# A change to a kernel

A Trainium2 kernel in raw Bass. Each change is traced through the code before it is run; then its result is given, and at the end why.

## The inputs

From the reference program:

~~~python
D_MODEL = 1024
BATCH = 1
SEQ = 1024
DEPTH = 1
HEAD_DIM = 64
N_SB_HEADS = 8
N_FOX_HEADS = 8
D_SB = N_SB_HEADS * HEAD_DIM
D_FOX = N_FOX_HEADS * HEAD_DIM
D_MIX = D_SB + D_FOX
D_IN = 3 * D_SB + 3 * D_FOX + D_MIX + N_FOX_HEADS
Q_BLOCK = 128
EPS = 1e-6
kernel_name = "hybrid_stickbreaking_fox_adaln"
_drawn_inputs = setup_inputs
def setup_inputs(seed: int = 0) -> dict:
    key = jax.random.key(seed)
    ks = jax.random.split(key, 12)
    x = jax.random.normal(ks[0], (BATCH, SEQ, D_MODEL), jnp.float32)
    c = jax.random.normal(ks[1], (BATCH, D_MODEL), jnp.float32)
    w_ada = jax.random.normal(ks[2], (DEPTH, D_MODEL, 3 * D_MODEL), jnp.float32) * (0.1 * D_MODEL ** -0.5)
    b_ada = jax.random.normal(ks[3], (DEPTH, 3 * D_MODEL), jnp.float32) * 0.02
    g_norm = 1.0 + 0.02 * jax.random.normal(ks[4], (DEPTH, D_MODEL), jnp.float32)
    w_in = jax.random.normal(ks[5], (DEPTH, D_MODEL, D_IN), jnp.float32) * (D_MODEL ** -0.5)
    b_f = (jnp.linspace(1.0, 6.0, N_FOX_HEADS, dtype=jnp.float32)[None, :]
           + 0.1 * jax.random.normal(ks[6], (DEPTH, N_FOX_HEADS), jnp.float32))
    g_grp = 1.0 + 0.02 * jax.random.normal(ks[7], (DEPTH, D_MIX), jnp.float32)
    w_out = jax.random.normal(ks[8], (DEPTH, D_MIX, D_MODEL), jnp.float32) * (D_MIX ** -0.5)
    g_final = 1.0 + 0.02 * jax.random.normal(ks[9], (D_MODEL,), jnp.float32)
    return {"x": x, "c": c, "w_ada": w_ada, "b_ada": b_ada, "g_norm": g_norm,
            "w_in": w_in, "b_f": b_f, "g_grp": g_grp, "w_out": w_out, "g_final": g_final}
def setup_inputs(seed=0):
    import zlib
    import numpy as np
    out = dict(_drawn_inputs(seed))
    spreads = {}
    factors = {'g_norm': 3.303, 'g_grp': 5.587, 'g_final': 2.848}
    for name, (base, spread) in spreads.items():
        noise = np.random.default_rng([zlib.crc32(name.encode()), seed]).standard_normal(out[name].shape)
        drawn = base * np.exp(spread * noise) if base else spread * noise
        out[name] = __import__('jax').numpy.asarray(drawn.astype(out[name].dtype))
    for name, factor in factors.items():
        out[name] = (out[name] * factor).astype(out[name].dtype)
    return out
~~~

## The kernel

This version passes the check below. Parts that the changes do not touch are left out, as marked.

~~~python
from contextlib import ExitStack
import numpy as np
import concourse.bass as bass
from concourse import mybir
def hybrid_trunk_kernel(nc, x, c, w_ada_t, b_ada_cols, g_norm_cols, w_in, b_f_col, g_grp_cols, w_out, g_final,
                        identity, out):
    fp32 = mybir.dt.float32
    fp32r = mybir.dt.float32r
    bf16 = mybir.dt.bfloat16
    ALU = mybir.AluOpType
    ACT = mybir.ActivationFunctionType
    P = 128
    SEQ, D = x.shape
    HD = 64
    DC = D // P
    TB = SEQ // P
    HALF = 512
    NHALF = SEQ // HALF
    N_TYPE = 512
    PAIRS = 2 * N_TYPE // P
    STEPS = 2 * TB
    UNITS = PAIRS * STEPS
    GROUPS = UNITS // 2
    EPS = 1e-6
    MASKED = -1e30
    SCALE = HD ** -0.5
    LOWEST = -3e38
    def is_sb(g):
        return (g // STEPS) % 2 == 0
    def unit(g):
        return g // STEPS, (g % STEPS) // TB, g % TB
    def pieces(g):
        n = (g % TB + 1) * P
        return [(a, min(a + HALF, n)) for a in range(0, n, HALF)]
    def tgroups(g):
        n = g % TB + 1
        return [(a, min(a + 4, n)) for a in range(0, n, 4)]
    def numbered(events):
        return {e: i + 1 for i, e in enumerate(events)}
# ... lines 40 to 45 left out
    N_FIRST = 4
# ... lines 47 to 50 left out
    def w_columns(p, kind):
        t, j = p % 2, p // 2
        if kind == "f":
            return w_in[:, 8 * N_TYPE:8 * N_TYPE + 8], 8
        base = 6 * N_TYPE + t * N_TYPE if kind == "g" else (3 * t + "qkv".index(kind)) * N_TYPE
        return w_in[:, base + P * j:base + P * (j + 1)], P
    all_units = list(range(UNITS))
    S_PIECE = numbered([(g, j) for g in all_units for j in range(len(pieces(g)))])
    SB_PIECE = numbered([(g, j) for g in all_units if is_sb(g) for j in range(len(pieces(g)))])
    FX_PIECE = numbered([(g, j) for g in all_units if not is_sb(g) for j in range(len(pieces(g)))])
    SB_UNIT = numbered([g for g in all_units if is_sb(g)])
    FX_UNIT = numbered([g for g in all_units if not is_sb(g)])
# ... lines 63 to 72 left out
    T_ITEM = numbered(t_items)
    T_HI = numbered([e for e in t_items if e[0] != "SS"])
    LO_UNITS = numbered([u for u in units if u[1] != "v"])
    Y_ORDER = [6, 0, 2, 4, 1, 3, 5, 7]
    Y_SPLIT = numbered(Y_ORDER)
    Y_AT = {1: 6, 2: 0, 3: 2, 4: 4, 5: 1, 6: 3, 8: 5}
    Y_LOADS = [0, 2, 4, 1, 3, 5]
    LAST = PAIRS - 1
    WO_FROM = 4
    OP_FROM = STEPS - TB
    x_tiles = x.rearrange("(t p) d -> t p d", p=P)
    out_tiles = out.rearrange("(t p) d -> t p d", p=P)
# ... lines 85 to 87 left out
    with ctx:
        def sb(name, shape, dt=fp32):
            return ctx.enter_context(nc.sbuf_tensor(name, shape, dt))
        def sem(name):
            return ctx.enter_context(nc.semaphore(name))
        y_dram = nc.dram_tensor("y_scratch", (PAIRS, P, SEQ), fp32, kind="Internal").ap()
        c_dram = nc.dram_tensor("forget_scratch", (8, SEQ), fp32, kind="Internal").ap()
        sb_dram = nc.dram_tensor("sb_out_scratch", (TB, P, D), fp32, kind="Internal").ap()
        gate_dram = nc.dram_tensor("gate_scratch", (1, D), fp32, kind="Internal").ap()
# ... lines 97 to 103 left out
        pt_hi = sb("pt_hi", [P, TB, 2 * P], fp32r)
        pt_lo = sb("pt_lo", [P, TB, 2 * P], fp32r)
        work = sb("work", [P, 9, SEQ])
        U = [work[:, 0, :], work[:, 1, :]]
        R = [work[:, 2, :], work[:, 3, :]]
        CUM = [work[:, 4, :], work[:, 5, :]]
        VT = work[:, 6, :]
        O_T = work[:, 7, :]
        G_T = work[:, 8, :]
# ... lines 113 to 124 left out
        ss_x = small[:, 72:80]
# ... lines 126 to 131 left out
        row_max = small[:, 164:168]
        neg_max = small[:, 168:170]
        row_sum = small[:, 170:172]
        row_inv = small[:, 172:174]
        bf_neg = small[0:8, 174:175]
        psum = ctx.enter_context(nc.psum_tensor("psum", [P, 8, 512], fp32))
        PROJ = [psum[:, 0, :], psum[:, 1, :]]
        SCORE = [psum[:, 2, :], psum[:, 3, :], psum[:, 4, :]]
        TRANS = [psum[:, 5, :], psum[:, 6, :]]
        OUT = psum[:, 7, :]
# ... lines 142 to 150 left out
        s_rv = sem("s_rv")
# ... lines 152 to 180 left out
        s_thi = sem("s_thi")
        s_tfree = sem("s_tfree")
        s_pv = sem("s_pv")
        s_pvs = sem("s_pvs")
        s_pvd = sem("s_pvd")
        s_y = sem("s_y")
        s_sq = sem("s_sq")
        s_yst = sem("s_yst")
        s_yld = [sem(f"s_yld{i}") for i in range(4)]
        s_yhi = sem("s_yhi")
        s_ylo = sem("s_ylo")
        s_zst = sem("s_zst")
        s_zld = [sem(f"s_zld{i}") for i in range(2)]
        s_wg = [sem(f"s_wg{i}") for i in range(4)]
        s_id = sem("s_id")
        s_gate = sem("s_gate")
        s_gst = sem("s_gst")
        s_row = sem("s_row")
        s_op = sem("s_op")
        s_osb = sem("s_osb")
        s_ofx = sem("s_ofx")
        s_gated = sem("s_gated")
        s_fin = sem("s_fin")
        s_fsq = sem("s_fsq")
        s_done = sem("s_done")
        s_xr = [sem(f"s_xr{i}") for i in range(2)]
        s_store = [sem(f"s_store{i}") for i in range(2)]
        block = ctx.enter_context(nc.Block())
        XBANK = [0, 1, 2, 3, 4, 5, 6, 7]
        def x_piece_bank(n):
            return XBANK[n] if n < 8 else XBANK[2 + (n - 8) % 6]
        def w_slot(b):
            return b % 2
        def y_parts(m):
            kind, j = m % 2, m // 2
            if kind == 0 and j < 3:
                flat = stacks[:, 0, :, :, :].rearrange("p h s n -> p (h s) n")
                return flat[:, 2 * j, :], flat[:, 2 * j + 1, :]
            if kind == 0:
                flat = v_stack[:, 0, :, :, :].rearrange("p h b n -> p h (b n)")
                return flat[:, 0, :], flat[:, 1, :]
            if j < 2:
                return tuple(w[:, j].rearrange("p c n -> p (c n)") for w in (w_hi, w_lo))
            return stacks[:, 1, j - 2, 0, :], stacks[:, 1, j - 2, 1, :]
        WA_SLOT = [6, 7, 8, 5]
        @block.sync
        def _(sp):
            sp.dma_start(CUM[0], c[0:1, :].partition_broadcast(P)).then_inc(s_c, 16)
            for t in range(4):
                sp.dma_start(work[:, t, :], x_tiles[t]).then_inc(s_x[t], 16)
            def load_w(b):
                p, kind = blocks[b]
                src, n = w_columns(p, kind)
                if b >= 1:
                    sp.wait_ge(s_wlo, b)
                sp.dma_start(w_raw[:, :, 0:n], src.rearrange("(c p) n -> p c n", p=P)).then_inc(s_wraw, 16)
            def load_wo(m):
                sp.wait_ge(s_wlo, len(blocks) + m)
                sp.dma_start(w_raw[:].rearrange("p c n -> p (c n)"), wo_tiles[m]).then_inc(s_wraw, 16)
            for n in range(2 * DC):
                if n == 3:
                    sp.wait_ge(s_cact, 1)
                if n >= 4:
                    sp.wait_ge(s_ada, n - 3)
                sp.dma_start(work[:, WA_SLOT[n % 4], :], ada_tiles[n]).then_inc(s_wa[n % 4], 16)
                if n == 3 or n == 7:
                    load_w(n // 4)
            sp.wait_ge(s_xt, DC)
            for t in range(4):
                sp.dma_start(work[:, t, :], x_tiles[4 + t]).then_inc(s_x[t], 16)
            load_w(2)
            def load_gate(n):
                sp.dma_start(work[:, n % 4, :], ada_tiles[2 * DC + n]).then_inc(s_wg[n % 4], 16)
            sp.wait_ge(s_xt, 2 * DC)
            for n in range(4):
                load_gate(n)
            load_w(3)
            for n in range(4, DC):
                sp.wait_ge(s_ada, 2 * DC + n - 3)
                load_gate(n)
            load_w(N_FIRST)
            sp.wait_ge(s_gate, 1)
            sp.dma_start(gate_dram.rearrange("a (b p) -> p (a b)", p=P), a_cols,
                         allow_slow_non_contiguous=True).then_inc(s_gst, 16)
            sp.wait_ge(s_f, 4)
            sp.dma_start(c_dram, CUM[0][0:8, :]).then_inc(s_cum, 16)
            def store_sb(t):
                sp.wait_ge(s_osb, t + 1)
                sp.dma_start(sb_dram[t], VT).then_inc(s_zst, 16)
            def load_y(k):
                if k == 0:
                    sp.wait_ge(s_prob, LAST * STEPS)
                if k >= 2:
                    sp.wait_ge(s_ylo, Y_SPLIT[Y_LOADS[k - 2]])
                sp.wait_ge(s_yst, 16 * (LAST - 1))
                sp.dma_start(R[k % 2], y_dram[Y_LOADS[k]]).then_inc(s_yld[k % 2], 16)
            for g in range(UNITS):
                p, i = g // STEPS, g % STEPS
                b = N_FIRST + 4 * p + i // 4 + 1
                if i % 4 == 0 and b < len(blocks):
                    load_w(b)
                if p == LAST:
                    if i == 0:
                        load_y(0)
                        load_y(1)
                    if 4 <= i < 8:
                        load_y(i - 2)
                    if WO_FROM <= i < WO_FROM + DC:
                        load_wo(i - WO_FROM)
                    if i > OP_FROM:
                        store_sb(i - OP_FROM - 1)
                if i == 2 and 1 <= p < LAST:
                    sp.wait_ge(s_y, p)
                    sp.dma_start(y_dram[p - 1], G_T).then_inc(s_yst, 16)
                if i == 3 and p % 2 == 0:
                    sp.wait_ge(s_cum, 16)
                    if p >= 2:
                        sp.wait_ge(s_logit, FX_PIECE[p * STEPS - 1, 1])
                    for a in range(2):
                        sp.dma_start(CUM[a], c_dram[p + a:p + a + 1, :].partition_broadcast(P)).then_inc(s_cumb, 16)
            store_sb(TB - 1)
            sp.wait_ge(s_logit, FX_PIECE[UNITS - 1, 1])
            sp.wait_ge(s_gst, 16)
            sp.dma_start(CUM[0], gate_dram[0:1, :].partition_broadcast(P)).then_inc(s_row, 16)
            sp.dma_start(CUM[1], g_final[0:1, :].partition_broadcast(P)).then_inc(s_row, 16)
            sp.wait_ge(s_t, T_ITEM["T", UNITS - 1, 1])
            sp.wait_ge(s_zst, 16 * TB)
            for t in range(TB):
                if t >= 2:
                    sp.wait_ge(s_fin, t - 1)
                sp.dma_start(U[t % 2], sb_dram[t]).then_inc(s_zld[t % 2], 16)
                if t == 0:
                    sp.wait_ge(s_sq, PAIRS)
                    sp.wait_ge(s_ylo, PAIRS)
                sp.dma_start(work[:, 7 + t % 2, :], x_tiles[t]).then_inc(s_xr[t % 2], 16)
                if t >= 1:
                    sp.wait_ge(s_done, t)
                    sp.dma_start(out_tiles[t - 1], R[(t - 1) % 2]).then_inc(s_store[(t - 1) % 2], 16)
            sp.wait_ge(s_done, TB)
            sp.dma_start(out_tiles[TB - 1], R[(TB - 1) % 2]).then_inc(s_store[(TB - 1) % 2], 16)
            for slot in range(2):
                sp.wait_ge(s_store[slot], 16 * TB // 2)
        @block.gpsimd
        def _(pool):
            nc.gpsimd.memset(mask_f[:], 0.0).then_inc(s_mask, 1)
            pool.wait_ge(s_mask, 1)
            nc.gpsimd.affine_select(out=mask_f[:, 0, :], in_=mask_f[:, 0, :], compare_op=ALU.is_gt, fill=MASKED,
                                    base=0, pattern=[[-1, P]], channel_multiplier=1).then_inc(s_mask, 1)
            nc.gpsimd.affine_select(out=mask_f[:, 1, :], in_=mask_f[:, 1, :], compare_op=ALU.is_ge, fill=MASKED,
                                    base=0, pattern=[[-1, P]], channel_multiplier=1).then_inc(s_mask, 1)
            def split_w(b):
                if b >= 2:
                    pool.wait_ge(s_proj, unit_no[blocks[b - 2] + (1,)] + 1)
                pool.wait_ge(s_wraw, 16 * (b + 1))
                nc.gpsimd.tensor_scalar(w_hi[:, w_slot(b)], w_raw[:], 1.0, 1.0, ALU.mult, ALU.mult).then_inc(s_whi, 1)
                pool.wait_ge(s_whi, b + 1)
                nc.gpsimd.tensor_tensor(w_lo[:, w_slot(b)], w_raw[:], w_hi[:, w_slot(b)].bitcast(fp32),
                                        ALU.subtract).then_inc(s_wlo, 1)
            def split_wo(m):
                n = len(blocks) + m
                pool.wait_ge(s_whi, n + 1)
                raw = w_raw[:].rearrange("p c n -> p (c n)")
                nc.gpsimd.tensor_tensor(h_lo[:, m, :], raw, h_hi[:, m, :].bitcast(fp32),
                                        ALU.subtract).then_inc(s_wlo, 1)
            split_w(0)
            split_w(1)
            for n in range(2 * DC):
                pool.wait_ge(s_hf, n + 1)
                th, d = n // DC, n % DC
                cols = slice(th * HALF, (th + 1) * HALF)
                nc.gpsimd.tensor_tensor(h_lo[:, d, cols], CUM[1][:, (n % 2) * HALF:(n % 2 + 1) * HALF],
                                        h_hi[:, d, cols].bitcast(fp32), ALU.subtract).then_inc(s_hlo, 1)
            split_w(2)
            split_w(3)
            def sb_probs(g):
                n = (g % TB + 1) * P
                pool.wait_ge(s_scan, SB_UNIT[g])
                nc.gpsimd.tensor_tensor(U[g % 2][:, 0:n - 1], U[g % 2][:, 0:n - 1], R[g % 2][:, 1:n],
                                        ALU.mult).then_inc(s_prob, 1)
            def fx_probs(g):
                n = (g % TB + 1) * P
                pool.wait_ge(s_inv, FX_UNIT[g])
                nc.gpsimd.tensor_scalar(U[g % 2][:, 0:n], U[g % 2][:, 0:n], row_inv[:, g % 2:g % 2 + 1], 1.0,
                                        ALU.mult, ALU.mult).then_inc(s_prob, 1)
            def finish_pair(p):
                pool.wait_ge(s_pvd, (p + 1) * STEPS // 2)
                pool.wait_ge(s_plo, LO_UNITS[p, "g", 1])
                nc.gpsimd.tensor_tensor(G_T, G_T, O_T, ALU.mult).then_inc(s_y, 1)
                if p + 1 < PAIRS:
                    pool.wait_ge(s_t, T_ITEM["V", p + 1, 1])
                nc.gpsimd.tensor_tensor(VT, O_T, O_T, ALU.mult).then_inc(s_sq, 1)
            split_w(N_FIRST)
            sb_probs(0)
            sb_probs(1)
            for g in range(UNITS):
                p, i = g // STEPS, g % STEPS
                if i == 0 and p >= 1:
                    finish_pair(p - 1)
                if g + 1 < UNITS and not is_sb(g + 1):
                    fx_probs(g + 1)
                if g + 2 < UNITS and is_sb(g + 2):
                    sb_probs(g + 2)
                b = N_FIRST + 4 * p + i // 4 + 1
                if i % 4 == 0 and b < len(blocks):
                    split_w(b)
                if p == LAST and WO_FROM <= i < WO_FROM + DC:
                    split_wo(i - WO_FROM)
            pool.wait_ge(s_pvd, GROUPS)
            pool.wait_ge(s_zst, 16 * TB)
            nc.gpsimd.tensor_tensor(VT, O_T, O_T, ALU.mult).then_inc(s_sq, 1)
            pool.wait_ge(s_row, 32)
            for t in range(TB - 1):
                pool.wait_ge(s_ofx, t + 1)
                nc.gpsimd.tensor_tensor(R[t % 2], R[t % 2], CUM[0], ALU.mult).then_inc(s_gated, 1)
        @block.scalar
        def _(act):
            act.dma_start(ident[:], identity).then_inc(s_id, 16)
            act.dma_start(b_ada_sb, b_ada_cols).then_inc(s_const, 16)
            act.dma_start(g_norm_sb, g_norm_cols).then_inc(s_const, 16)
            act.dma_start(g_grp_sb, g_grp_cols).then_inc(s_const, 16)
            act.dma_start(b_f_sb, b_f_col).then_inc(s_const, 16)
            act.wait_ge(s_c, 16)
            nc.scalar.activation(CUM[1], CUM[0], ACT.Sigmoid).then_inc(s_csig, 1)
            def x_squares(h):
                for t in range(4 * h, 4 * h + 4):
                    act.wait_ge(s_x[t % 4], 16 * (h + 1))
                    nc.scalar.activation(h_lo[:, t % 4 + 4, :] if h == 0 else pt_hi[:, 4 * (t % 2):4 * (t % 2) + 4, :],
                                         work[:, t % 4, :] if h == 0
                                         else work[:, t % 4, :].rearrange("p (a n) -> p a n", a=4), ACT.Square,
                                         accum_out=ss_x[:, t:t + 1]).then_inc(s_ssx, 1)
                    if h == 1 and t < 6:
                        act.wait_ge(s_ssx, t + 1)
                act.wait_ge(s_rv, h + 1)
                nc.scalar.activation(rms_s[:, 4 * h:4 * h + 4], rms_v[:, 4 * h:4 * h + 4], ACT.Sqrt).then_inc(s_rs, 1)
            def h_piece(n):
                th, d = n // DC, n % DC
                act.wait_ge(s_xt, n + 1)
                nc.scalar.activation(h_hi[:, d, th * HALF:(th + 1) * HALF], psum[:, x_piece_bank(n), :],
                                     ACT.Identity, scale=a_cols[:, d:d + 1],
                                     bias=ada[:, d:d + 1]).then_inc(s_hhi, 1)
            def proj_out(u):
# ... lines 422 to 436 left out
                elif kind == "v":
                    if p >= 2:
                        act.wait_ge(s_tfree, T_ITEM["SS", p - 2, 0])
                    nc.scalar.activation(VT[:, cols], bank, ACT.Copy).then_inc(s_phi, 1)
                elif kind == "g":
                    if p == LAST:
                        act.wait_ge(s_ylo, Y_SPLIT[LAST - 1])
                    elif p >= 1:
                        act.wait_ge(s_yst, 16 * p)
                    nc.scalar.activation(G_T[:, cols], bank, ACT.Sigmoid).then_inc(s_phi, 1)
                else:
                    nc.scalar.activation(CUM[1][0:8, cols], bank[0:8, :], ACT.Abs, bias=b_f_sb).then_inc(s_phi, 1)
            def scores_out(g):
                for j, (a, e) in enumerate(pieces(g)):
                    if is_sb(g):
                        if j == 0 and g >= 2:
                            act.wait_ge(s_t, T_ITEM["T", g - 2, len(tgroups(g - 2)) - 1])
                        act.wait_ge(s_score, S_PIECE[g, j])
                        bank = SCORE[(S_PIECE[g, j] - 1) % 3][:, 0:e - a]
# ... lines 456 to 462 left out
            def values_out(q):
                a = (q // (TB // 2)) % 2
                act.wait_ge(s_pv, q + 1)
                if q >= 2:
                    act.wait_ge(s_pvd, q - 1)
                nc.scalar.activation(o_shift[a * HD:(a + 1) * HD, q % 2, :], OUT[HD:P, 0:2 * P],
                                     ACT.Copy).then_inc(s_pvs, 1)
            def vt_out(p):
                for j in range(2):
                    n = T_ITEM["V", p, j]
                    act.wait_ge(s_t, n)
                    bank = TRANS[(n - 1) % 2].rearrange("p (b d) -> p b d", d=P)
                    for a in range(2):
                        last = nc.scalar.activation(v_stack[:, p % 2, a, 4 * j:4 * j + 4, 0:HD],
                                                    bank[:, :, a * HD:(a + 1) * HD], ACT.Copy)
                    last.then_inc(s_thi, 1)
            def pt_out(g):
                for j, (a, e) in enumerate(tgroups(g)):
                    n = T_ITEM["T", g, j]
                    act.wait_ge(s_t, n)
                    if j == 0 and g % 2 == 0 and g >= 2:
                        act.wait_ge(s_pv, g // 2)
                    bank = TRANS[(n - 1) % 2][:, 0:(e - a) * P].rearrange("p (b q) -> p b q", q=P)
                    nc.scalar.activation(pt_hi[:, a:e, (g % 2) * P:(g % 2 + 1) * P], bank,
                                         ACT.Copy).then_inc(s_thi, 1)
            def final_square(t):
                act.wait_ge(s_fin, t + 1)
                nc.scalar.activation(pt_hi[:].rearrange("p a n -> p (a n)")[:, (t % 2) * D:(t % 2 + 1) * D], R[t % 2],
                                     ACT.Square, accum_out=ss_x[:, t:t + 1]).then_inc(s_fsq, 1)
                act.wait_ge(s_rv, 5 + t)
                nc.scalar.activation(row_sum[:, t % 2:t % 2 + 1], row_max[:, t % 2:t % 2 + 1],
                                     ACT.Sqrt).then_inc(s_rs, 1)
            def wo_hi(m):
                if m == 0:
                    act.wait_ge(s_proj, len(units))
                act.wait_ge(s_wraw, 16 * (len(blocks) + m + 1))
                nc.scalar.activation(h_hi[:, m, :], w_raw[:].rearrange("p c n -> p (c n)"),
                                     ACT.Copy).then_inc(s_whi, 1)
            def sb_part_out(t):
                act.wait_ge(s_op, t + 1)
                if t >= 1:
                    act.wait_ge(s_zst, 16 * t)
                nc.scalar.activation(VT.rearrange("p (a n) -> p a n", a=2), psum[:, 0:2, :], ACT.Copy,
                                     scale=rms_y[:, t:t + 1]).then_inc(s_osb, 1)
            x_squares(0)
            act.wait_ge(s_acol, 3)
            for n in range(DC):
                h_piece(n)
            x_squares(1)
# ... lines 512 to 519 left out
            act.wait_ge(s_phi, 2 * N_FIRST)
            nc.scalar.activation(CUM[1][0:8, :], CUM[1][0:8, :], ACT.Exp, scale=-1.0).then_inc(s_fa, 1)
            act.wait_ge(s_fa, 1)
            nc.scalar.activation(CUM[1][0:8, :], CUM[1][0:8, :], ACT.Ln, bias=1.0).then_inc(s_fa, 1)
            act.wait_ge(s_ada, 3 * DC)
            scores_out(0)
            scores_out(1)
            for g in range(UNITS):
# ... lines 528 to 531 left out
                if p == LAST and i == 5:
                    act.wait_ge(s_rv, 3)
                    nc.scalar.activation(rms_s[:, 0:TB], rms_v[:, 0:TB], ACT.Sqrt).then_inc(s_rs, 1)
                if p == LAST and WO_FROM <= i < WO_FROM + DC:
# ... lines 536 to 547 left out
            values_out(GROUPS - 1)
            act.wait_ge(s_rv, 4)
            nc.scalar.activation(rms_s[:, TB:2 * TB], rms_v[:, TB:2 * TB], ACT.Sqrt).then_inc(s_rs, 1)
            act.wait_ge(s_pv, GROUPS)
# ... lines 552 to 554 left out
        def _(dve):
            refined = [0]
            def inverse_root(y, v, s, t, number):
                steps = refined[0]
                dve.wait_ge(s_rs, number)
                nc.vector.reciprocal(y, s).then_inc(s_rn, 1)
                dve.wait_ge(s_rn, steps + 1)
                nc.vector.tensor_tensor(t, y, y, ALU.mult).then_inc(s_rn, 1)
                dve.wait_ge(s_rn, steps + 2)
                nc.vector.tensor_tensor(t, t, v, ALU.mult).then_inc(s_rn, 1)
                dve.wait_ge(s_rn, steps + 3)
                nc.vector.tensor_scalar(t, t, -0.5, 1.5, ALU.mult, ALU.add).then_inc(s_rn, 1)
                dve.wait_ge(s_rn, steps + 4)
                nc.vector.tensor_tensor(y, y, t, ALU.mult).then_inc(s_rn, 1)
                dve.wait_ge(s_rn, steps + 5)
                refined[0] += 5
            def mean_square(v, ss, n):
                nc.vector.tensor_scalar(v, ss, 1.0 / n, EPS, ALU.mult, ALU.add).then_inc(s_rv, 1)
            def normalise_x(h):
                dve.wait_ge(s_ssx, 4 * h + 4)
                mean_square(rms_v[:, 4 * h:4 * h + 4], ss_x[:, 4 * h:4 * h + 4], D)
                dve.wait_ge(s_rv, h + 1)
                inverse_root(rms_y[:, 4 * h:4 * h + 4], rms_v[:, 4 * h:4 * h + 4], rms_s[:, 4 * h:4 * h + 4],
                             rms_t[:, 4 * h:4 * h + 4], h + 1)
                for t in range(4):
                    nc.vector.tensor_scalar(work[:, t, :], work[:, t, :], rms_y[:, 4 * h + t:4 * h + t + 1], None,
                                            ALU.mult).then_inc(s_xn, 1)
            nc.vector.memset(ones[:], 1.0).then_inc(s_ones, 1)
            nc.vector.memset(ss_o, 0.0).then_inc(s_ones, 1)
            dve.wait_ge(s_csig, 1)
            nc.vector.tensor_tensor(CUM[0], CUM[0], CUM[1], ALU.mult).then_inc(s_cact, 1)
            dve.wait_ge(s_cact, 1)
            def ada_column(n, stage, loaded, loads):
                dve.wait_ge(loaded, 16 * loads)
                junk = h_lo[:, n % 4, :] if n < 2 * DC else pt_lo[:, 4 * (n % 2):4 * (n % 2) + 4, :]
                if n >= 2 * DC:
                    stage = stage.rearrange("p (a n) -> p a n", a=4)
                c_act = CUM[0] if n < 2 * DC else CUM[0].rearrange("p (a n) -> p a n", a=4)
                if n >= 2:
                    dve.wait_ge(s_ada, n - 1)
                nc.vector.tensor_tensor_reduce(out=junk, in0=stage, in1=c_act, scale=1.0, scalar=0.0,
                                               op0=ALU.mult, op1=ALU.add,
                                               accum_out=ada[:, n:n + 1]).then_inc(s_ada, 1)
# ... lines 598 to 603 left out
            nc.vector.tensor_tensor(ada[:, 0:2 * DC], ada[:, 0:2 * DC], b_ada_sb[:, 0:2 * DC],
                                    ALU.add).then_inc(s_acol, 1)
            dve.wait_ge(s_acol, 1)
            nc.vector.tensor_scalar(a_cols[:], ada[:, DC:2 * DC], 1.0, None, ALU.add).then_inc(s_acol, 1)
            dve.wait_ge(s_acol, 2)
            nc.vector.tensor_tensor(a_cols[:], a_cols[:], g_norm_sb, ALU.mult).then_inc(s_acol, 1)
            dve.wait_ge(s_acol, 3)
            def h_piece(n):
                dve.wait_ge(s_hhi, n + 1)
                if n >= 2:
                    dve.wait_ge(s_hlo, n - 1)
                d = n % DC
                nc.vector.tensor_scalar(CUM[1][:, (n % 2) * HALF:(n % 2 + 1) * HALF], psum[:, x_piece_bank(n), :],
                                        a_cols[:, d:d + 1], ada[:, d:d + 1], ALU.mult, ALU.add).then_inc(s_hf, 1)
            def proj_out(u):
                p, kind, th = units[u]
# ... lines 620 to 638 left out
                elif kind == "g":
                    nc.vector.scalar_tensor_tensor(out=G_T[:, cols], in0=bank, scalar=g_grp_sb[:, p_col(p):p_col(p) + 1],
                                                   in1=G_T[:, cols], op0=ALU.mult, op1=ALU.mult).then_inc(s_plo, 1)
                else:
                    if th == 0:
                        nc.vector.tensor_scalar(bf_neg, b_f_sb, -1.0, None, ALU.mult).then_inc(s_f, 1)
                        dve.wait_ge(s_f, 1)
                    nc.vector.tensor_scalar(G_T[0:8, cols], bank[0:8, :], -1.0, bf_neg, ALU.mult,
                                            ALU.add).then_inc(s_plo, 1)
            def p_col(p):
                return (p % 2) * (PAIRS // 2) + p // 2
            def scores_out(g):
                n = (g % TB + 1) * P
                if is_sb(g):
                    dve.wait_ge(s_sig, SB_PIECE[g, len(pieces(g)) - 1])
                    nc.vector.tensor_tensor_scan(R[g % 2][:, 0:n][:, ::-1], R[g % 2][:, 0:n][:, ::-1],
                                                 R[g % 2][:, 0:n][:, ::-1], 1.0, ALU.mult,
# ... lines 656 to 659 left out
                if g % TB == 0:
                    dve.wait_ge(s_cumb, 32 * (g // (2 * STEPS) + 1))
                dve.wait_ge(s_t, T_ITEM["T", g - 2, len(tgroups(g - 2)) - 1])
                if k > 2:
                    dve.wait_ge(s_max, k - 2)
                for j, (a, e) in enumerate(pieces(g)):
                    dve.wait_ge(s_score, S_PIECE[g, j])
                    nc.vector.tensor_tensor_reduce(
                        out=U[slot][:, a:e], in0=SCORE[(S_PIECE[g, j] - 1) % 3][:, 0:e - a],
                        in1=CUM[unit(g)[1]][:, a:e], scale=1.0, scalar=LOWEST, op0=ALU.add, op1=ALU.max,
                        accum_out=row_max[:, 2 * slot + j:2 * slot + j + 1]).then_inc(s_logit, 1)
                dve.wait_ge(s_logit, FX_PIECE[g, len(pieces(g)) - 1])
                nc.vector.tensor_reduce(neg_max[:, slot:slot + 1], row_max[:, 2 * slot:2 * slot + len(pieces(g))],
                                        op=ALU.max, axis=mybir.AxisListType.X, negate=True).then_inc(s_max, 1)
            def inverse_sum(g):
                dve.wait_ge(s_exp, FX_UNIT[g])
                nc.vector.reciprocal(row_inv[:, g % 2:g % 2 + 1], row_sum[:, g % 2:g % 2 + 1]).then_inc(s_inv, 1)
            def values_out(q):
                a = (q // (TB // 2)) % 2
                qb = (2 * q) % TB
                dve.wait_ge(s_pvs, q + 1)
                if q % (STEPS // 2) == 0 and q > 0:
                    dve.wait_ge(s_sq, q // (STEPS // 2))
                nc.vector.tensor_tensor(O_T[a * HD:(a + 1) * HD, qb * P:(qb + 2) * P], OUT[0:HD, 0:2 * P],
                                        o_shift[a * HD:(a + 1) * HD, q % 2, :], ALU.add).then_inc(s_pvd, 1)
            def vt_out(p):
                for j in range(2):
                    n = T_ITEM["V", p, j]
                    dve.wait_ge(s_thi, T_HI["V", p, j])
                    bank = TRANS[(n - 1) % 2].rearrange("p (b d) -> p b d", d=P)
                    for a in range(2):
                        last = nc.vector.tensor_tensor(v_stack[:, p % 2, a, 4 * j:4 * j + 4, HD:P],
                                                       bank[:, :, a * HD:(a + 1) * HD],
                                                       v_stack[:, p % 2, a, 4 * j:4 * j + 4, 0:HD].bitcast(fp32),
                                                       ALU.subtract)
                    last.then_inc(s_tfree, 1)
            def squares_out(p):
                n = T_ITEM["SS", p, 0]
                dve.wait_ge(s_t, n)
                if p >= 2:
                    dve.wait_ge(s_tfree, T_ITEM["SS", p - 2, 0])
                cols = slice((p % 2) * TB, (p % 2 + 1) * TB)
                nc.vector.tensor_tensor(ss_o[:, cols], TRANS[(n - 1) % 2][:, 0:TB], ss_o[:, cols],
                                        ALU.add).then_inc(s_tfree, 1)
            def pt_out(g):
                for j, (a, e) in enumerate(tgroups(g)):
                    n = T_ITEM["T", g, j]
                    dve.wait_ge(s_thi, T_HI["T", g, j])
                    bank = TRANS[(n - 1) % 2][:, 0:(e - a) * P].rearrange("p (b q) -> p b q", q=P)
                    q0 = (g % 2) * P
                    nc.vector.tensor_tensor(pt_lo[:, a:e, q0:q0 + P], bank, pt_hi[:, a:e, q0:q0 + P].bitcast(fp32),
                                            ALU.subtract).then_inc(s_tfree, 1)
            def split_y(m, source):
                hi, lo = y_parts(m)
                n = Y_SPLIT[m]
                nc.vector.tensor_copy(hi, source).then_inc(s_yhi, 1)
                dve.wait_ge(s_yhi, n)
                nc.vector.tensor_tensor(lo, source, hi.bitcast(fp32), ALU.subtract).then_inc(s_ylo, 1)
            def early_y(m):
                if m == LAST - 1:
                    dve.wait_ge(s_y, LAST)
                    split_y(m, G_T)
                    return
                k = Y_LOADS.index(m)
                dve.wait_ge(s_yld[k % 2], 16 * (k // 2 + 1))
                if m == 1:
                    dve.wait_ge(s_proj, len(units))
                if m == 5:
                    dve.wait_ge(s_score, S_PIECE[LAST * STEPS + TB - 1, 1])
                split_y(m, R[k % 2])
            for n in range(DC):
# ... lines 731 to 749 left out
            nc.vector.scalar_tensor_tensor(out=a_cols[:], in0=ada[:, 2 * DC:3 * DC], scalar=1.0,
                                           in1=b_ada_sb[:, 2 * DC:3 * DC], op0=ALU.add,
                                           op1=ALU.add).then_inc(s_gate, 1)
            dve.wait_ge(s_plo, LO_UNITS[-1, "f", 1])
            nc.vector.tensor_scalar(G_T[0:8, :], G_T[0:8, :], 0.0, None, ALU.max).then_inc(s_f, 1)
            dve.wait_ge(s_f, 2)
            dve.wait_ge(s_fa, 2)
            nc.vector.tensor_tensor_scan(CUM[0][0:8, :], G_T[0:8, :], CUM[1][0:8, :], 0.0, ALU.add,
                                         ALU.add).then_inc(s_f, 2)
            scores_out(0)
            scores_out(1)
            for g in range(UNITS):
# ... lines 762 to 773 left out
                if i == 4 and p >= 1:
                    squares_out(p - 1)
                    if p == LAST:
                        dve.wait_ge(s_tfree, T_ITEM["SS", LAST - 1, 0])
                        mean_square(rms_v[:, 0:TB], ss_o[:, 0:TB], N_TYPE)
                if p == LAST and i == 6:
                    inverse_root(rms_y[:, 0:TB], rms_v[:, 0:TB], rms_s[:, 0:TB], rms_t[:, 0:TB], 3)
                pt_out(g)
                if g + 2 < UNITS:
                    scores_out(g + 2)
            values_out(GROUPS - 1)
            dve.wait_ge(s_pvd, GROUPS)
            dve.wait_ge(s_plo, LO_UNITS[LAST, "g", 1])
            nc.vector.tensor_tensor(G_T, G_T, O_T, ALU.mult).then_inc(s_y, 1)
            dve.wait_ge(s_y, PAIRS)
            split_y(LAST, G_T)
            squares_out(LAST)
            dve.wait_ge(s_tfree, T_ITEM["SS", LAST, 0])
            mean_square(rms_v[:, TB:2 * TB], ss_o[:, TB:2 * TB], N_TYPE)
            dve.wait_ge(s_rv, 4)
            inverse_root(rms_y[:, TB:2 * TB], rms_v[:, TB:2 * TB], rms_s[:, TB:2 * TB], rms_t[:, TB:2 * TB], 4)
            def add_parts(t):
                slot = t % 2
                dve.wait_ge(s_op, TB + t + 1)
                dve.wait_ge(s_zld[slot], 16 * (t // 2 + 1))
                if t >= 2:
                    dve.wait_ge(s_store[slot], 16 * (t // 2))
                nc.vector.scalar_tensor_tensor(out=R[slot].rearrange("p (a n) -> p a n", a=2),
                                               in0=psum[:, 2 * (t % 4):2 * (t % 4) + 2, :],
                                               scalar=rms_y[:, TB + t:TB + t + 1],
                                               in1=U[slot].rearrange("p (a n) -> p a n", a=2), op0=ALU.mult,
                                               op1=ALU.add).then_inc(s_ofx, 1)
            add_parts(0)
            for t in range(TB):
                slot = t % 2
                if t + 1 < TB:
                    add_parts(t + 1)
                else:
                    dve.wait_ge(s_ofx, TB)
                    dve.wait_ge(s_row, 32)
                    nc.vector.tensor_tensor(R[slot], R[slot], CUM[0], ALU.mult).then_inc(s_gated, 1)
                dve.wait_ge(s_gated, t + 1)
                dve.wait_ge(s_xr[slot], 16 * (t // 2 + 1))
                nc.vector.tensor_tensor(R[slot], R[slot], work[:, 7 + slot, :], ALU.add).then_inc(s_fin, 1)
                dve.wait_ge(s_fsq, t + 1)
                mean_square(row_max[:, slot:slot + 1], ss_x[:, t:t + 1], D)
                dve.wait_ge(s_rv, 5 + t)
                inverse_root(row_inv[:, slot:slot + 1], row_max[:, slot:slot + 1], row_sum[:, slot:slot + 1],
                             neg_max[:, slot:slot + 1], 5 + t)
                nc.vector.scalar_tensor_tensor(out=R[slot], in0=R[slot], scalar=row_inv[:, slot:slot + 1],
                                               in1=CUM[1], op0=ALU.mult, op1=ALU.mult).then_inc(s_done, 1)
        @block.tensor
        def _(pe):
            pe.wait_ge(s_id, 16)
            pe.wait_ge(s_xn, 4)
            def transpose_x(n):
                th, d = n // DC, n % DC
                if n >= 8:
                    pe.wait_ge(s_xn, 8)
                    pe.wait_ge(s_hf, n - 5)
                for t in range(4):
                    last = nc.tensor.transpose(psum[:, x_piece_bank(n), t * P:(t + 1) * P],
                                               work[:, t, d * P:(d + 1) * P], ident[:])
                last.then_inc(s_xt, 1)
            def proj(u, first, last_chunk):
                p, kind, th = units[u]
                b = block_no[p, kind]
                bank = PROJ[u % 2]
                cols = slice(th * HALF, (th + 1) * HALF)
                if first == 0:
                    pe.wait_ge(s_wlo, b + 1)
                    if u in (0, 2):
                        pe.wait_ge(s_hlo, (th + 1) * DC)
                    if u >= 2:
                        before = units[u - 2]
                        if before[1] == "v":
                            pe.wait_ge(s_phi, u - 1)
                        else:
                            pe.wait_ge(s_plo, LO_UNITS[before])
                for c_ in range(first, last_chunk):
# ... lines 854 to 882 left out
            def next_bank(item):
                n = T_ITEM[item]
                if n > 2:
                    pe.wait_ge(s_tfree, n - 2)
                return TRANS[(n - 1) % 2]
            def transpose_v(p):
                pe.wait_ge(s_phi, unit_no[p, "v", 1] + 1)
                for j in range(2):
                    bank = next_bank(("V", p, j))
                    for k in range(4):
                        last = nc.tensor.transpose(bank[:, k * P:(k + 1) * P],
                                                   VT[:, (4 * j + k) * P:(4 * j + k + 1) * P], ident[:])
                    last.then_inc(s_t, 1)
            def transpose_probs(g):
                pe.wait_ge(s_prob, g + 1)
                for j, (a, e) in enumerate(tgroups(g)):
                    bank = next_bank(("T", g, j))
                    for k in range(a, e):
                        last = nc.tensor.transpose(bank[:, (k - a) * P:(k - a + 1) * P],
                                                   U[g % 2][:, k * P:(k + 1) * P], ident[:])
                    last.then_inc(s_t, 1)
            def sum_squares(p):
                pe.wait_ge(s_sq, p + 1)
                bank = next_bank(("SS", p, 0))
                for t in range(TB):
                    last = nc.tensor.matmul(bank[:, t:t + 1], VT[:, t * P:(t + 1) * P], ones[:], start=True, stop=True)
                last.then_inc(s_t, 1)
            def values(q):
                p, a, qb = unit(2 * q)
                g = 2 * q + 1
                pe.wait_ge(s_tfree, T_ITEM["T", g, len(tgroups(g)) - 1])
                if q >= 1:
                    pe.wait_ge(s_pvd, q)
                for k in range(qb + 2):
                    c0 = 0 if k <= qb else P
                    for n, src in enumerate((pt_hi, pt_lo)):
                        last = nc.tensor.matmul(OUT[:, c0:2 * P], v_stack[:, p % 2, a, k, :], src[:, k, c0:2 * P],
                                                start=(k == 0 and n == 0), stop=(k == qb + 1 and n == 1))
                last.then_inc(s_pv, 1)
            def out_proj(t, kind, pairs):
                bank = 2 * (t % 4) if kind == 1 else 0
                if kind == 0 and t == 0:
                    pe.wait_ge(s_wlo, len(blocks) + PAIRS // 2)
                    pe.wait_ge(s_ylo, Y_SPLIT[4])
                    pe.wait_ge(s_plo, LO_UNITS[LAST, "g", 1])
                if kind == 0 and t >= 1:
                    pe.wait_ge(s_osb, t)
                if kind == 1 and pairs[0] == 0 and t == 0:
                    pe.wait_ge(s_wlo, len(blocks) + DC)
                    pe.wait_ge(s_ylo, Y_SPLIT[5])
                    pe.wait_ge(s_osb, TB)
                if kind == 1 and pairs[0] == 0 and t >= 4:
                    pe.wait_ge(s_ofx, t - 3)
                if kind == 1 and pairs[-1] == PAIRS // 2 - 1 and t == 0:
                    pe.wait_ge(s_ylo, Y_SPLIT[LAST])
                for j in pairs:
                    m = kind * (PAIRS // 2) + j
# ... lines 940 to 983 left out
            for t in range(2):
                out_proj(t, 1, [PAIRS // 2 - 1])
            pe.wait_ge(s_tfree, T_ITEM["SS", LAST, 0])
            for t in range(2, TB):
                out_proj(t, 1, range(PAIRS // 2))
def kernel(x, c, w_ada, b_ada, g_norm, w_in, b_f, g_grp, w_out, g_final):
    import concourse.bacc as bacc
    from concourse.bass_utils import run_bass_kernel_spmd
    def columns(v):
        return np.ascontiguousarray(np.asarray(v).reshape(-1, 128).T)
# ... lines 994 to 1009 left out
    args = [nc.dram_tensor(n, a.shape, mybir.dt.from_np(a.dtype), kind="ExternalInput").ap()
            for n, a in arrays.items()]
    out = nc.dram_tensor("out_x", (seq, d), mybir.dt.float32, kind="ExternalOutput").ap()
# ... lines 1013 to 1016 left out
~~~

## The check

Each version is built for the chip and then run in the instruction-level simulator with its race detector on. The run must end, and the outputs must be finite and agree with the reference within bounds. A version can fail by a data race, a semaphore race, a deadlock, NaN or inf, wrong values, a read of memory that it has not written, or a refusal by the build. The simulator fills memory that was never written with NaN and refuses most reads of bytes that still belong to an earlier tile.

## Change 1, to the kernel above

~~~diff
--- before.py
+++ after.py
@@ -204,7 +204,7 @@
         s_fsq = sem("s_fsq")
         s_done = sem("s_done")
         s_xr = [sem(f"s_xr{i}") for i in range(2)]
-        s_store = [sem(f"s_store{i}") for i in range(2)]
+        s_store = [sem(f"s_store{i}") for i in range(3)]
         block = ctx.enter_context(nc.Block())
         XBANK = [0, 1, 2, 3, 4, 5, 6, 7]
         def x_piece_bank(n):
@@ -222,6 +222,7 @@
             if j < 2:
                 return tuple(w[:, j].rearrange("p c n -> p (c n)") for w in (w_hi, w_lo))
             return stacks[:, 1, j - 2, 0, :], stacks[:, 1, j - 2, 1, :]
+        RES = [work[:, 2, :], work[:, 3, :], work[:, 6, :]]
         WA_SLOT = [6, 7, 8, 5]
         @block.sync
         def _(sp):
@@ -264,6 +265,9 @@
                          allow_slow_non_contiguous=True).then_inc(s_gst, 16)
             sp.wait_ge(s_f, 4)
             sp.dma_start(c_dram, CUM[0][0:8, :]).then_inc(s_cum, 16)
+            def store(t):
+                sp.wait_ge(s_done, t + 1)
+                sp.dma_start(out_tiles[t], RES[t % 3]).then_inc(s_store[t % 3], 16)
             def store_sb(t):
                 sp.wait_ge(s_osb, t + 1)
                 sp.dma_start(sb_dram[t], VT).then_inc(s_zst, 16)
@@ -313,13 +317,12 @@
                     sp.wait_ge(s_sq, PAIRS)
                     sp.wait_ge(s_ylo, PAIRS)
                 sp.dma_start(work[:, 7 + t % 2, :], x_tiles[t]).then_inc(s_xr[t % 2], 16)
-                if t >= 1:
-                    sp.wait_ge(s_done, t)
-                    sp.dma_start(out_tiles[t - 1], R[(t - 1) % 2]).then_inc(s_store[(t - 1) % 2], 16)
-            sp.wait_ge(s_done, TB)
-            sp.dma_start(out_tiles[TB - 1], R[(TB - 1) % 2]).then_inc(s_store[(TB - 1) % 2], 16)
-            for slot in range(2):
-                sp.wait_ge(s_store[slot], 16 * TB // 2)
+                if t >= 2:
+                    store(t - 2)
+            store(TB - 2)
+            store(TB - 1)
+            for slot in range(3):
+                sp.wait_ge(s_store[slot], 16 * len(range(slot, TB, 3)))
         @block.gpsimd
         def _(pool):
             nc.gpsimd.memset(mask_f[:], 0.0).then_inc(s_mask, 1)
@@ -391,7 +394,7 @@
             pool.wait_ge(s_row, 32)
             for t in range(TB - 1):
                 pool.wait_ge(s_ofx, t + 1)
-                nc.gpsimd.tensor_tensor(R[t % 2], R[t % 2], CUM[0], ALU.mult).then_inc(s_gated, 1)
+                nc.gpsimd.tensor_tensor(RES[t % 3], RES[t % 3], CUM[0], ALU.mult).then_inc(s_gated, 1)
         @block.scalar
         def _(act):
             act.dma_start(ident[:], identity).then_inc(s_id, 16)
@@ -487,7 +490,7 @@
                                          ACT.Copy).then_inc(s_thi, 1)
             def final_square(t):
                 act.wait_ge(s_fin, t + 1)
-                nc.scalar.activation(pt_hi[:].rearrange("p a n -> p (a n)")[:, (t % 2) * D:(t % 2 + 1) * D], R[t % 2],
+                nc.scalar.activation(pt_hi[:].rearrange("p a n -> p (a n)")[:, (t % 2) * D:(t % 2 + 1) * D], RES[t % 3],
                                      ACT.Square, accum_out=ss_x[:, t:t + 1]).then_inc(s_fsq, 1)
                 act.wait_ge(s_rv, 5 + t)
                 nc.scalar.activation(row_sum[:, t % 2:t % 2 + 1], row_max[:, t % 2:t % 2 + 1],
@@ -796,32 +799,42 @@
                 slot = t % 2
                 dve.wait_ge(s_op, TB + t + 1)
                 dve.wait_ge(s_zld[slot], 16 * (t // 2 + 1))
-                if t >= 2:
-                    dve.wait_ge(s_store[slot], 16 * (t // 2))
-                nc.vector.scalar_tensor_tensor(out=R[slot].rearrange("p (a n) -> p a n", a=2),
+                if t == 2:
+                    dve.wait_ge(s_tfree, T_ITEM["SS", LAST, 0])
+                if t >= 3:
+                    dve.wait_ge(s_store[t % 3], 16 * (t // 3))
+                nc.vector.scalar_tensor_tensor(out=RES[t % 3].rearrange("p (a n) -> p a n", a=2),
                                                in0=psum[:, 2 * (t % 4):2 * (t % 4) + 2, :],
                                                scalar=rms_y[:, TB + t:TB + t + 1],
                                                in1=U[slot].rearrange("p (a n) -> p a n", a=2), op0=ALU.mult,
                                                op1=ALU.add).then_inc(s_ofx, 1)
-            add_parts(0)
-            for t in range(TB):
+                if t == TB - 1:
+                    dve.wait_ge(s_ofx, TB)
+                    dve.wait_ge(s_gated, TB - 1)
+                    nc.vector.tensor_tensor(RES[t % 3], RES[t % 3], CUM[0], ALU.mult).then_inc(s_gated, 1)
+            def add_residual(t):
+                dve.wait_ge(s_gated, t + 1)
+                dve.wait_ge(s_xr[t % 2], 16 * (t // 2 + 1))
+                nc.vector.tensor_tensor(RES[t % 3], RES[t % 3], work[:, 7 + t % 2, :], ALU.add).then_inc(s_fin, 1)
+            def mean_of_tile(t):
+                dve.wait_ge(s_fsq, t + 1)
+                mean_square(row_max[:, t % 2:t % 2 + 1], ss_x[:, t:t + 1], D)
+            def final_norm(t):
                 slot = t % 2
-                if t + 1 < TB:
-                    add_parts(t + 1)
-                else:
-                    dve.wait_ge(s_ofx, TB)
-                    dve.wait_ge(s_row, 32)
-                    nc.vector.tensor_tensor(R[slot], R[slot], CUM[0], ALU.mult).then_inc(s_gated, 1)
-                dve.wait_ge(s_gated, t + 1)
-                dve.wait_ge(s_xr[slot], 16 * (t // 2 + 1))
-                nc.vector.tensor_tensor(R[slot], R[slot], work[:, 7 + slot, :], ALU.add).then_inc(s_fin, 1)
-                dve.wait_ge(s_fsq, t + 1)
-                mean_square(row_max[:, slot:slot + 1], ss_x[:, t:t + 1], D)
-                dve.wait_ge(s_rv, 5 + t)
                 inverse_root(row_inv[:, slot:slot + 1], row_max[:, slot:slot + 1], row_sum[:, slot:slot + 1],
                              neg_max[:, slot:slot + 1], 5 + t)
-                nc.vector.scalar_tensor_tensor(out=R[slot], in0=R[slot], scalar=row_inv[:, slot:slot + 1],
+                nc.vector.scalar_tensor_tensor(out=RES[t % 3], in0=RES[t % 3], scalar=row_inv[:, slot:slot + 1],
                                                in1=CUM[1], op0=ALU.mult, op1=ALU.mult).then_inc(s_done, 1)
+            dve.wait_ge(s_row, 32)
+            for t in range(TB + 2):
+                if t >= 2:
+                    mean_of_tile(t - 2)
+                if t < TB:
+                    add_parts(t)
+                if 1 <= t <= TB:
+                    add_residual(t - 1)
+                if t >= 2:
+                    final_norm(t - 2)
         @block.tensor
         def _(pe):
             pe.wait_ge(s_id, 16)
~~~

### Trace

1. Hunks in order.
 - `s_store` grows from two semaphores to three.
 - New `RES = [work[:, 2, :], work[:, 3, :], work[:, 6, :]]`, which is R[0], R[1] and VT.
 - Sync gains `store(t)` on `RES[t % 3]` and `s_store[t % 3]`; its tail loop stores tile t-2 instead of t-1.
 - Pool gating uses `RES[t % 3]`.
 - ACT `final_square` reads `RES[t % 3]`.
 - DVE: the final loop is split into `add_parts`, `add_residual`, `mean_of_tile` and `final_norm`, staggered over TB+2 = 10 trips. The `s_row` wait moves ahead of the loop, `dve.wait_ge(s_rv, 5 + t)` disappears, and waits on `s_tfree` and `s_gated` appear.

2. Is VT free when tile 2 is written into it? The last users are the ACT `sb_part_out` writes, the `store_sb` DMAs, the pool square and PE `sum_squares(LAST)`. The pool runs `pool.wait_ge(s_zst, 16 * TB)` before its square and then raises s_sq to PAIRS. PE waits on `s_sq` p+1, reads VT and raises s_t; DVE `squares_out` waits on s_t and raises s_tfree. `add_parts(2)` waits for exactly that through `dve.wait_ge(s_tfree, T_ITEM["SS", LAST, 0])`. The chain covers every earlier reader and writer of VT. R[0] and R[1] for tiles 0 and 1 were last read by DVE's own `split_y`, with the s_ylo increments long past.

3. Reuse of result slots. Slot 0 holds tiles 0, 3, 6; slot 1 holds 1, 4, 7; slot 2 holds 2, 5. `add_parts(3)` waits on s_store[0] for 16 (tile 0), `add_parts(4)` on [1] for 16, `add_parts(5)` on [2] for 16, `add_parts(6)` on [0] for 32, `add_parts(7)` on [1] for 32. Each count equals the number of earlier stores in that slot. Sync's last waits are 48, 48, 32 from `16 * len(range(slot, TB, 3))`, matching 3, 3, 2 stores. Could two stores in flight fill one wait? Store 3 needs s_done 4, which DVE raises after `add_parts(3)` has seen tile 0's full 16. The same holds for the other pairs, so partial DMA increments, which the Trainium skill on DMA warns of, cannot mix.

4. DVE order by trips.
 - Trip 0: add_parts(0).
 - Trip 1: add_parts(1), add_residual(0).
 - Trip 2: mean(0), add_parts(2), add_residual(1), norm(0).
 - Trip 5: mean(3), add_parts(5), add_residual(4), norm(3).
 - Trip 7: mean(5), add_parts(7) with its gate, add_residual(6), norm(5).
 - Trip 8: mean(6), add_residual(7), norm(6).
 - Trip 9: mean(7), norm(7).

5. Does this order deadlock with Sync? Sync at t = 2 waits for s_fin 1, given in DVE trip 1, which needs only loads 0 and 1. Sync then loads U[0] and x tile 2 and only afterwards enters store(0), waiting for s_done 1. DVE trip 2 needs s_zld[0] at 32, already issued, so norm(0) is reached. At t = 5 Sync needs s_fin 4 (trip 4), loads tile 5, then store(3) needs s_done 4 from trip 5. `add_parts(5)` needs store(2), which Sync issued at its t = 4 after s_done 3 from trip 4. After the loop store(6) and store(7) need trips 8 and 9, which need no further loads. No cycle there.

6. ACT and DVE. `final_square(t)` waits for s_fin t+1, squares, raises s_fsq, waits for s_rv 5+t and takes the root. Trip 2: mean(0) needs s_fsq 1, which follows s_fin 1 from trip 1, and raises s_rv 5; ACT gives s_rs 5; norm(0) waits for 5. ACT then goes to tile 1 on s_fin 2, raised in trip 2. On trip 9 mean(7) needs s_fsq 8, following s_fin 8 from trip 8. All waits precede nothing they depend on. The ACT call loop lies in omitted lines; the diff does not change them.

7. Pool and the last gate. Pool tile 6 needs s_ofx 7, raised in trip 6. In trip 7 DVE waits for s_ofx 8, then `dve.wait_ge(s_gated, TB - 1)`, then multiplies RES[1] and makes s_gated 8. This gate now precedes add_residual(6), so without that wait two engines' increments could mix; the line fixes the order. add_residual(7) waits for 8. CUM[0] is ready by `dve.wait_ge(s_row, 32)` before the loop; those two DMAs wait on s_logit and s_gst only, not on the final loop, so the earlier wait cannot hang.

8. The removed s_rv wait: can the `t*v` product read row_max before `mean_square` finishes? `inverse_root` first waits for s_rs 5+t, and ACT raises that only after `act.wait_ge(s_rv, 5 + t)`. The write is ordered through ACT.

9. Two-column scratch, now with two tiles in flight. row_max[t%2] is rewritten by mean(t) in trip t+2; norm(t-2) ended in trip t, with s_rn waits after each reader, and ACT's root of it is covered by s_rs. row_sum is rewritten by ACT after s_rv 5+t, later than the reciprocal of t-2, which s_rn closed. neg_max is closed the same way.

10. row_inv deserves a question: the last product of tile t-2 reads it and DVE never waits directly on s_done. `add_parts(t+1)` in trip t+1 waits for the store of tile (t+1)-3 = t-2, which follows s_done. That serves up to t = 6. For t = 7 there is no add_parts(8). Is product 5 ordered before reciprocal 7 on row_inv column 1? s_fin 8 of add_residual(7) comes after product 5 on the same queue; mean(7) waits for s_fsq 8, which follows it, and norm(6)'s s_rn waits also lie between. The Trainium skill's PSUM page calls VectorE's queue strict FIFO, and its VectorE page says the next op does not start until the pipe empties; the waited increments belong to instructions after product 5. Closed, though by a longer path than before.

11. RES contents within a tile. add_parts writes, s_ofx; pool multiplies, s_gated; DVE adds, s_fin; ACT reads, s_fsq; mean(t) waits s_fsq before norm(t) writes, s_done; store waits s_done t+1. Each hand-over is named.

12. Input slots. U[t%2] and work 7+t%2 are reloaded after s_fin t-1, raised by add_residual(t-2) in trip t-1, later than add_parts(t-2). Both readers are done. The s_zld and s_xr waits of t-2 are also past, so no increments mix. The pt_hi junk halves: s_fin t+1 comes after mean(t-2) consumed s_fsq t-1, so the second write to a half is ordered.

13. PSUM: add_parts(t) reads banks 2*(t%4) and the next after s_op TB+t+1, and PE's tile t ≥ 4 waits for s_ofx t-3, the reader of those banks. Operand kinds are unchanged; work 6 is fp32 SBUF like 2 and 3. One more semaphore is a small growth, its total not formed here.

14. Weighing: no fault has been found. The riskiest new access is tile 2's write into VT, closed by the `s_tfree` wait on `T_ITEM["SS", LAST, 0]`; the next is row_inv for tile 7, closed through s_fsq and s_rn. The forecast is that the version runs to the end with right values.

Verdict before the run: it passes the check (chance of passing: 89 in 100).

### Result

The version passed the check.

## Why change 1 passed

A near version failed with a semaphore race:

~~~text
SemaphoreRace: DVE (I-4192) waits for semaphore $173 s_gated >= 7, which can be met by Pool (I-827) (incremented it to 7) and also by DVE (I-4190) (incremented it to 8): on hardware the wait may pass after either.
~~~

From that version to this one:

~~~diff
--- before.py
+++ after.py
@@ -811,4 +811,5 @@
                 if t == TB - 1:
                     dve.wait_ge(s_ofx, TB)
+                    dve.wait_ge(s_gated, TB - 1)
                     nc.vector.tensor_tensor(RES[t % 3], RES[t % 3], CUM[0], ALU.mult).then_inc(s_gated, 1)
             def add_residual(t):
~~~

The change most easily breaks at the last tile's gating product. In trip 7, `add_parts(7)` multiplies by CUM[0] on DVE and increments `s_gated`; only afterwards does `add_residual(6)` wait for `s_gated` >= 7, a value meant to say that Pool has gated tile 6. `dve.wait_ge(s_ofx, TB)` says nothing about Pool.

`dve.wait_ge(s_gated, TB - 1)` keeps it right: DVE adds its increment only once all seven of Pool's are in. The near version lacks exactly this line, and its message names the pair for the wait `s_gated >= 7`: Pool (I-827), incrementing to 7, and DVE (I-4190), incrementing to 8. If DVE's increment landed while Pool's count stood at 6, `add_residual(6)` could add into RES[0] before or during Pool's multiply; that order is not run. The deciding rule, that a wait must not be satisfiable by either of two unordered increments, comes from the message.

In the kernel before change 1, DVE's gate came in trip t = 7, after trip 6 had already passed its own `s_gated` >= 7 wait, so program order protected it. The simulator pass says nothing about a chip run.

The trace in hindsight. Step 7 decided it, naming the wait and the mixing it prevents. Step 7 is also false in "those two DMAs wait on s_logit and s_gst only": on the same queue `store_sb(TB - 1)` comes first, with its wait for `s_osb` 8. That wait is fed before the final loop, so no hang follows. Step 10 cites "the next op does not start until the pipe empties" without the Trainium skill's exception that an op not held starts earlier; the in-order queue and the later s_fsq and s_rn waits still carry the closing. Step 6 rested on the left-out ACT call loop. The result settles, for the simulator, the VT reuse and row_inv doubts. Step 14 ranked VT riskiest, while the near version broke at the gate.

To carry over. When a reordering moves one engine's increment ahead of its own wait on a semaphore that another engine also increments, check that the moved increment is ordered after the other engine's increments that the wait counts.
